# One-hot product buffer deepened from two slots to four, with the expert-id scratch halved and its phase-one and sample tenants rehomed

A Trainium2 kernel in raw Bass, reviewed for correctness before it was run.

## The reference

~~~python
import jax, jax.numpy as jnp
from jax import lax
import numpy as np
D_MODEL = 1024
BATCH = 1
SEQ = 1024
DEPTH = 1
DEC_BATCH = 8
DEC_SEQ = 8
PAST_LEN = 8192
PAGE_SIZE = 128
RET_HEADS = 8
RET_DK = 64
RET_DV = D_MODEL // RET_HEADS
RET_CHUNK = 128
ROPE_BASE = 10000.0
LRU_WIDTH = D_MODEL
LRU_BLOCKS = 16
LRU_BW = LRU_WIDTH // LRU_BLOCKS
CONV_W = 4
LRU_C = 8.0
PEER_HEADS = 8
PEER_NKEYS = 128
PEER_N = PEER_NKEYS * PEER_NKEYS
PEER_DKEY = 256
PEER_HALF = PEER_DKEY // 2
PEER_TOPK = 16
PEER_BLOCK = 128
Q_W = RET_HEADS * RET_DK
V_W = RET_HEADS * RET_DV
IN_WIDTH = 2 * Q_W + 2 * V_W + 2 * LRU_WIDTH + 2 * D_MODEL
EPS = 1e-6
kernel_name = "hybrid_retention_rglru_peer_adaln_step"
F32 = jnp.float32
def rmsnorm(x, w):
    xf = x.astype(F32)
    y = xf * lax.rsqrt(jnp.mean(xf * xf, axis=-1, keepdims=True) + EPS)
    return (y * w.astype(F32)).astype(x.dtype)
def rope(t, pos):
    half = t.shape[-1] // 2
    inv = jnp.power(ROPE_BASE, -jnp.arange(half, dtype=F32) / half)
    ang = pos.astype(F32)[:, None] * inv[None, :]
    cos = jnp.cos(ang)[None, :, None, :]
    sin = jnp.sin(ang)[None, :, None, :]
    t1 = t[..., :half].astype(F32)
    t2 = t[..., half:].astype(F32)
    return jnp.concatenate([t1 * cos - t2 * sin, t1 * sin + t2 * cos], axis=-1)
def retention(q, k, v, S0):
    B, L, H, _ = q.shape
    dv = v.shape[-1]
    C = RET_CHUNK if L % RET_CHUNK == 0 else L
    nc = L // C
    log_g = jnp.log1p(-jnp.exp2(-5.0 - jnp.arange(H, dtype=F32)))
    idx = jnp.arange(C, dtype=F32)
    diff = idx[:, None] - idx[None, :]
    mask = jnp.where(diff[None] >= 0, jnp.exp(jnp.maximum(diff, 0.0)[None] * log_g[:, None, None]), 0.0)
    xi = jnp.exp((idx[:, None] + 1.0) * log_g[None, :])
    zeta = jnp.exp((C - 1.0 - idx[:, None]) * log_g[None, :])
    g_chunk = jnp.exp(C * log_g)
    def to_chunks(t):
        return t.astype(F32).reshape(B, nc, C, H, t.shape[-1]).transpose(1, 0, 2, 3, 4)
    def step(S, inp):
        qc, kc, vc = inp
        scores = jnp.einsum('bnhd,bmhd->bhnm', qc, kc) * mask
        o = (jnp.einsum('bhnm,bmhv->bnhv', scores, vc)
             + jnp.einsum('bnhd,bhdv->bnhv', qc, S) * xi[None, :, :, None])
        S = S * g_chunk[None, :, None, None] + jnp.einsum('bmhd,bmhv->bhdv', kc * zeta[None, :, :, None], vc)
        return S, o
    S, o = lax.scan(step, S0.astype(F32), (to_chunks(q), to_chunks(k), to_chunks(v)))
    o = o.transpose(1, 0, 2, 3, 4).reshape(B, L, H, dv)
    return o, S
def head_groupnorm(o, w):
    B, L = o.shape[:2]
    mean = jnp.mean(o, axis=-1, keepdims=True)
    var = jnp.mean(jnp.square(o - mean), axis=-1, keepdims=True)
    y = (o - mean) * lax.rsqrt(var + EPS)
    return y.reshape(B, L, -1) * w.astype(F32)
def causal_conv(x, buf, w, b):
    L = x.shape[1]
    xp = jnp.concatenate([buf.astype(x.dtype), x], axis=1)
    y = b + sum(xp[:, j:j + L] * w[j] for j in range(CONV_W))
    return y, xp[:, L:]
def rg_lru(xl, h0, w_a, b_a, w_x, b_x, lam):
    B, L, W = xl.shape
    xb = xl.reshape(B, L, LRU_BLOCKS, LRU_BW)
    r = jax.nn.sigmoid(jnp.einsum('blnd,nde->blne', xb, w_a).reshape(B, L, W) + b_a)
    i = jax.nn.sigmoid(jnp.einsum('blnd,nde->blne', xb, w_x).reshape(B, L, W) + b_x)
    log_a = (-LRU_C * jax.nn.softplus(-lam.astype(F32))) * r.astype(F32)
    a = jnp.exp(log_a)
    mult = jnp.sqrt(-jnp.expm1(2.0 * log_a))
    bterm = mult * (i * xl).astype(F32)
    bterm = bterm.at[:, 0].add(a[:, 0] * h0.astype(F32))
    def combine(e1, e2):
        a1, b1 = e1
        a2, b2 = e2
        return a1 * a2, a2 * b1 + b2
    _, h = lax.associative_scan(combine, (a, bterm), axis=1)
    return h.astype(xl.dtype), h[:, -1]
def peer(x, w_q, k1, k2, u_tab, v_tab):
    B, L, D = x.shape
    T = B * L
    xf = x.reshape(T, D)
    q = (xf @ w_q).reshape(T, PEER_HEADS, PEER_DKEY)
    s1 = jnp.einsum('thd,nd->thn', q[..., :PEER_HALF], k1).astype(F32)
    s2 = jnp.einsum('thd,nd->thn', q[..., PEER_HALF:], k2).astype(F32)
    v1, i1 = lax.top_k(s1, PEER_TOPK)
    v2, i2 = lax.top_k(s2, PEER_TOPK)
    cand = (v1[..., :, None] + v2[..., None, :]).reshape(T, PEER_HEADS, PEER_TOPK * PEER_TOPK)
    sc, pidx = lax.top_k(cand, PEER_TOPK)
    e1 = jnp.take_along_axis(i1, pidx // PEER_TOPK, axis=-1)
    e2 = jnp.take_along_axis(i2, pidx % PEER_TOPK, axis=-1)
    n_sel = PEER_HEADS * PEER_TOPK
    expert = (e1 * PEER_NKEYS + e2).reshape(T, n_sel)
    g = jax.nn.softmax(sc, axis=-1).reshape(T, n_sel).astype(x.dtype)
    n_blk = -(-T // PEER_BLOCK)
    pad = n_blk * PEER_BLOCK - T
    if pad > 0:
        xf = jnp.pad(xf, ((0, pad), (0, 0)))
        expert = jnp.pad(expert, ((0, pad), (0, 0)))
        g = jnp.pad(g, ((0, pad), (0, 0)))
    def blk(args):
        xb, eb, gb = args
        act = jax.nn.gelu(jnp.einsum('td,tkd->tk', xb, u_tab[eb]))
        return jnp.einsum('tk,tkd->td', gb * act, v_tab[eb])
    out = lax.map(blk, (xf.reshape(n_blk, PEER_BLOCK, D),
                        expert.reshape(n_blk, PEER_BLOCK, n_sel),
                        g.reshape(n_blk, PEER_BLOCK, n_sel)))
    return out.reshape(n_blk * PEER_BLOCK, D)[:T].reshape(B, L, D)
def layer(x, c, S0, h0, conv0, pos_offset, w_ada, b_ada, norm1_w, w_in, ret_gn_w, conv_w, conv_b,
          lru_wa, lru_ba, lru_wx, lru_bx, lru_lambda, w_out, norm2_w, peer_wq, peer_k1, peer_k2,
          peer_u, peer_v):
    B, L, _ = x.shape
    mod = jax.nn.silu(c) @ w_ada + b_ada
    sh1, sc1, g1, sh2, sc2, g2 = jnp.split(mod[:, None, :], 6, axis=-1)
    hn = rmsnorm(x, norm1_w) * (1.0 + sc1) + sh1
    proj = hn @ w_in
    widths = [Q_W, Q_W, V_W, V_W, LRU_WIDTH, LRU_WIDTH, D_MODEL, D_MODEL]
    points, acc = [], 0
    for wdt in widths[:-1]:
        acc += wdt
        points.append(acc)
    q, k, v, g_ret, x_lru, g_lru, gate_a, gate_b = jnp.split(proj, points, axis=-1)
    pos = jnp.arange(L, dtype=jnp.int32) + pos_offset
    q = rope(q.reshape(B, L, RET_HEADS, RET_DK), pos)
    k = rope(k.reshape(B, L, RET_HEADS, RET_DK), pos) * (RET_DK ** -0.5)
    o, S = retention(q, k, v.reshape(B, L, RET_HEADS, RET_DV), S0)
    ret_out = jax.nn.silu(g_ret) * head_groupnorm(o, ret_gn_w).astype(x.dtype)
    xl, conv_new = causal_conv(x_lru, conv0, conv_w, conv_b)
    hseq, h_last = rg_lru(xl, h0, lru_wa, lru_ba, lru_wx, lru_bx, lru_lambda)
    lru_out = hseq * jax.nn.gelu(g_lru)
    merged = jax.nn.sigmoid(gate_a) * ret_out + jax.nn.sigmoid(gate_b) * lru_out
    x = x + g1 * (merged @ w_out)
    hn2 = rmsnorm(x, norm2_w) * (1.0 + sc2) + sh2
    x = x + g2 * peer(hn2, peer_wq, peer_k1, peer_k2, peer_u, peer_v)
    return x, S, h_last, conv_new
def run_group(x, c, S0, h0, conv0, pos_offset, layer_weights, final_norm_w):
    Ss, hs, cs = [], [], []
    for l in range(DEPTH):
        x, S, h, cb = layer(x, c, S0[l], h0[l], conv0[l], pos_offset, *[w[l] for w in layer_weights])
        Ss.append(S.astype(x.dtype))
        hs.append(h.astype(x.dtype))
        cs.append(cb.astype(x.dtype))
    return rmsnorm(x, final_norm_w), jnp.stack(Ss), jnp.stack(hs), jnp.stack(cs)
def setup_inputs(seed: int = 0) -> dict:
    key = jax.random.key(seed)
    ks = jax.random.split(key, 32)
    nrm = lambda k, shape, s: jax.random.normal(k, shape, F32) * s
    gain = lambda k, shape: 1.0 + 0.05 * jax.random.normal(k, shape, F32)
    a0 = jax.random.uniform(ks[17], (DEPTH, LRU_WIDTH), F32, minval=0.9, maxval=0.999)
    return {
        "x_prompt": nrm(ks[0], (BATCH, SEQ, D_MODEL), 1.0),
        "x_sample": nrm(ks[1], (DEC_BATCH, DEC_SEQ, D_MODEL), 1.0),
        "c_prompt": nrm(ks[2], (BATCH, D_MODEL), 1.0),
        "c_sample": nrm(ks[3], (DEC_BATCH, D_MODEL), 1.0),
        "state_ret": nrm(ks[4], (DEPTH, DEC_BATCH, RET_HEADS, RET_DK, RET_DV), 0.5),
        "state_lru": nrm(ks[5], (DEPTH, DEC_BATCH, LRU_WIDTH), 0.5),
        "state_conv": nrm(ks[6], (DEPTH, DEC_BATCH, CONV_W - 1, LRU_WIDTH), 1.0),
        "w_ada": nrm(ks[7], (DEPTH, D_MODEL, 6 * D_MODEL), 0.5 * D_MODEL ** -0.5),
        "b_ada": nrm(ks[8], (DEPTH, 6 * D_MODEL), 0.01),
        "norm1_w": gain(ks[9], (DEPTH, D_MODEL)),
        "w_in": nrm(ks[10], (DEPTH, D_MODEL, IN_WIDTH), D_MODEL ** -0.5),
        "ret_gn_w": gain(ks[11], (DEPTH, V_W)),
        "conv_w": nrm(ks[12], (DEPTH, CONV_W, LRU_WIDTH), CONV_W ** -0.5),
        "conv_b": nrm(ks[13], (DEPTH, LRU_WIDTH), 0.01),
        "lru_wa": nrm(ks[14], (DEPTH, LRU_BLOCKS, LRU_BW, LRU_BW), LRU_BW ** -0.5),
        "lru_ba": nrm(ks[15], (DEPTH, LRU_WIDTH), 0.01),
        "lru_wx": nrm(ks[16], (DEPTH, LRU_BLOCKS, LRU_BW, LRU_BW), LRU_BW ** -0.5),
        "lru_bx": nrm(ks[18], (DEPTH, LRU_WIDTH), 0.01),
        "lru_lambda": jnp.log(a0) - jnp.log1p(-a0),
        "w_out": nrm(ks[19], (DEPTH, D_MODEL, D_MODEL), D_MODEL ** -0.5),
        "norm2_w": gain(ks[20], (DEPTH, D_MODEL)),
        "peer_wq": nrm(ks[21], (DEPTH, D_MODEL, PEER_HEADS * PEER_DKEY), D_MODEL ** -0.5),
        "peer_k1": nrm(ks[22], (DEPTH, PEER_NKEYS, PEER_HALF), PEER_HALF ** -0.5),
        "peer_k2": nrm(ks[23], (DEPTH, PEER_NKEYS, PEER_HALF), PEER_HALF ** -0.5),
        "peer_u": nrm(ks[24], (DEPTH, PEER_N, D_MODEL), D_MODEL ** -0.5),
        "peer_v": nrm(ks[25], (DEPTH, PEER_N, D_MODEL), 1.0),
        "final_norm_w": gain(ks[26], (D_MODEL,)),
    }
def reference(x_prompt, x_sample, c_prompt, c_sample, state_ret, state_lru, state_conv, w_ada, b_ada,
              norm1_w, w_in, ret_gn_w, conv_w, conv_b, lru_wa, lru_ba, lru_wx, lru_bx, lru_lambda,
              w_out, norm2_w, peer_wq, peer_k1, peer_k2, peer_u, peer_v, final_norm_w):
    layer_weights = (w_ada, b_ada, norm1_w, w_in, ret_gn_w, conv_w, conv_b, lru_wa, lru_ba, lru_wx,
                     lru_bx, lru_lambda, w_out, norm2_w, peer_wq, peer_k1, peer_k2, peer_u, peer_v)
    dt = x_prompt.dtype
    S0_p = jnp.zeros((DEPTH, BATCH, RET_HEADS, RET_DK, RET_DV), dt)
    h0_p = jnp.zeros((DEPTH, BATCH, LRU_WIDTH), dt)
    conv0_p = jnp.zeros((DEPTH, BATCH, CONV_W - 1, LRU_WIDTH), dt)
    y_prompt, ret_prompt, lru_prompt, conv_prompt = run_group(
        x_prompt, c_prompt, S0_p, h0_p, conv0_p, 0, layer_weights, final_norm_w)
    y_sample, ret_sample, lru_sample, conv_sample = run_group(
        x_sample, c_sample, state_ret, state_lru, state_conv, PAST_LEN, layer_weights, final_norm_w)
    return (y_prompt, y_sample, ret_prompt, lru_prompt, conv_prompt, ret_sample, lru_sample, conv_sample)
_drawn_inputs = setup_inputs
def setup_inputs(seed=0):
    import zlib
    import numpy as np
    out = dict(_drawn_inputs(seed))
    spreads = {}
    factors = {'ret_gn_w': 3.738, 'lru_ba': 24.815, 'lru_bx': 8.0}
    for name, (base, spread) in spreads.items():
        noise = np.random.default_rng([zlib.crc32(name.encode()), seed]).standard_normal(out[name].shape)
        drawn = base * np.exp(spread * noise) if base else spread * noise
        out[name] = __import__('jax').numpy.asarray(drawn.astype(out[name].dtype))
    for name, factor in factors.items():
        out[name] = (out[name] * factor).astype(out[name].dtype)
    return out
~~~

## The kernel before

This version passed the check below.

Parts that the change does not touch are left out, as marked.

~~~python
import math
from contextlib import ExitStack
import numpy as np
import concourse.bass as bass
from concourse import mybir
F32 = mybir.dt.float32
U32 = mybir.dt.uint32
BF16 = mybir.dt.bfloat16
ALU = mybir.AluOpType
ACT = mybir.ActivationFunctionType
AX = mybir.AxisListType.X
P = 128
D = 1024
KC = D // P
SEQ = 1024
NB, NS = 8, 8
TS = NB * NS
T = SEQ + TS
NT = SEQ // P + 1
TPAD = NT * P
H = 8
DK = 64
CONV = 4
HIST = CONV - 1
FIRST = 2 * P
LATER = SEQ - FIRST
TA = FIRST + TS
CW = DK + DK + P
TOPK = 16
NKEY = 128
EPS = 1e-6
PAST = 8192
CUT = LATER // 2
BANK = 512
STAIRS = ((0, 1, 16, 0), (1, 1, 8, 16), (2, 2, 5, 24), (4, 4, 3, 34), (8, 8, 1, 46))
NCAND = 54
ID_STEP = 2 * NKEY * NKEY
ADA_W = 512
ADA_CH = ADA_W // P
COLS = 4
ROWS = 32 * (COLS - 1) + 1 + NB
NSLAB = 6 * D // ADA_W
EARLY = (2, 3, 0, 1)
NMOD = 6 * KC
SH1, SC1, G1, SH2, SC2, G2 = 0, 8, 16, 24, 32, 40
V_N1, V_N2, V_GN, V_CB, V_CW, V_BA, V_BX, V_LAM, V_FN, NVEC = 0, 1, 2, 3, 4, 8, 9, 10, 11, 12
LOW = -3.0e38
GT = 2 * P
NGRP = SEQ // GT
SG = 0
XG = ((0, GT + TS), (GT + TS, GT), (2 * GT + TS, GT), (3 * GT + TS, GT))
PW = 2 * NKEY
HK = NKEY // 2
VB, SB, VD = 4, 4, 6
QB = P // SB
TURN_AT = 8
EB = 4
NSU = H // 2
NUNIT = NGRP * H + NSU
NDG = NGRP - 1
SAMPLE = NT - 1
NPIECE = 16
LOW_K = 3
LINKS = 13
TKU = 17
FIRST_Q, LAST_Q = -2, 4 * NDG - 3
TILES = (0, SAMPLE) + tuple(range(1, NT - 1))
SLOTS = 14
ORDER = (0, 1, 8, 2, 3, 4, 5, 6, 7)
def width(t):
    return TS if t == SAMPLE else P
def job_starts():
# ... lines 73 to 84 left out
AHEAD = 20
TAIL = DOT0[NT - 2] + P // 2 + AHEAD
SUM6, SUM7 = SUM0[NT - 3], SUM0[NT - 2]
WIDE, VW = TAIL + 24, 11
PE_FROM, NDIAG = SUM6 + P // 2 + AHEAD, 4
HALF_B, END_B = 160, 350
# ... lines 91 to 105 left out
ROW_USES = row_uses()
def stages():
# ... lines 108 to 116 left out
    return rows
def steps(row):
    _, n0, n1, m0, m1, count = row
    first, pieces = int(m0 * NPIECE), int((m1 - m0) * NPIECE)
# ... lines 121 to 188 left out
class Chain:
    def __init__(self, eng, sem):
        self.eng, self.sem, self.base, self.k, self.off = eng, sem, 0, 0, None
    def __call__(self, ins):
        self.k += 1
        ins.then_inc(self.sem, 1)
        at = self.base + self.k
        self.eng.wait_ge(self.sem, at if self.off is None else self.off + at)
    def loop(self, i, per):
        self.flat()
# ... lines 199 to 204 left out
def program(nc, I, O, S):
    ctx = ExitStack()
    def sem(name):
        return ctx.enter_context(nc.semaphore(name))
    def sb(c, name, shape, dt=F32):
        return c.enter_context(nc.sbuf_tensor(name, shape, dt))
    def bc(ap, axis, shape):
        return ap.unsqueeze(axis).broadcast_to(shape)
    def pslice(z, bank, n):
# ... lines 214 to 222 left out
    with ctx:
        vacc = ctx.enter_context(nc.psum_tensor("vacc", [P, KC, GT], F32))
        scat = [ctx.enter_context(nc.psum_tensor(f"scat{i}", [P, 512], F32)) for i in range(2)]
        tps = ctx.enter_context(nc.psum_tensor("tps", [P, 512], F32))
        nps = ctx.enter_context(nc.psum_tensor("nps", [P, 512], F32))
# ... lines 228 to 233 left out
        W = sb(ctx, "W", [P, NKEY, GT])
        flat = W[:, :, :].rearrange("p e t -> p (e t)")
        def carve(home, lo, shape):
            n = math.prod(shape[1:])
            ap = home[0:shape[0], lo:lo + n]
# ... lines 239 to 243 left out
        def early_tile(shape):
            lo, n = bump[0], math.prod(shape[1:])
            bump[0] += n
            assert bump[0] <= top[0]
            return carve(flat, lo, shape)
        fnw = sb(ctx, "fnw", [P, KC])
        g1T, sh2T, gain2, g2T = (sb(ctx, n, [P, KC, 1 + NB]) for n in ("g1T", "sh2T", "gain2", "g2T"))
# ... lines 251 to 253 left out
        epsb = sb(ctx, "epsb", [P, 1])
        fold = sb(ctx, "fold", [P, 1 + NB])
        rows = sb(ctx, "rows", [P, VD, D])
        vbuf = sb(ctx, "vbuf", [P, VB, D])
        htok = sb(ctx, "htok", [P, 2, D])
        eidx = sb(ctx, "eidx", [P, 2, 2, P], U32)
        gw = sb(ctx, "gw", [P, 2, 2, H, TOPK])
        scr = sb(ctx, "scr", [P, 2, 2 * PW])
        tvf = sb(ctx, "tvf", [P, 2, 2, 2, TOPK])
        tv = tvf[:, :, 0, :, :]
        ti = sb(ctx, "ti", [P, 2, 2, TOPK], U32)
        ccid = sb(ctx, "ccid", [P, 2, 2, NCAND])
        cand, cid = ccid[:, 0, :, :], ccid[:, 1, :, :]
        bp, bpf = sb(ctx, "bp", [P, 2, TOPK], U32), sb(ctx, "bpf", [P, 2, TOPK])
        place = sb(ctx, "place", [P, 2, TOPK])
        hot = sb(ctx, "hot", [P, 2, TOPK, NCAND])
        gsum = sb(ctx, "gsum", [P, 2 * H])
        iota4 = sb(ctx, "iota4", [P, NKEY, 2], BF16)
        oh2 = sb(ctx, "oh2", [P, 2, SB, NKEY], BF16)
        oh1 = sb(ctx, "oh1", [P, EB, SB // 2, HK, 2], BF16)
        oh1w = sb(ctx, "oh1w", [P, 2, 3, SB // 2, HK, 2], BF16)
        e1s, e2s = sb(ctx, "e1s", [P, GT], BF16), sb(ctx, "e2s", [P, GT])
        wpart = sb(ctx, "wpart", [P, GT // SB, 3, SB // 2, 2], BF16)
        x3 = sb(ctx, "x3", [P, KC, GT])
        sqb = sb(ctx, "sqb", [P, KC // 2, GT])
        rs4, rss = sb(ctx, "rs4", [P, GT]), sb(ctx, "rss", [P, TS])
        ef = sb(ctx, "ef", [P, 2, P])
        dots = [sb(ctx, f"dots{u}", [P, P]) for u in range(3)]
        sel = ef[:, 0, 0:TS]
        rows_, vbuf_, htok_ = (t[:, :, :].rearrange("p a b -> p (a b)") for t in (rows, vbuf, htok))
        hot_ = hot[:, :, :, :].rearrange("p t k n -> p (t k n)")
        x3_, sqb_ = (t[:, :, :].rearrange("p k t -> p (k t)") for t in (x3, sqb))
        scr_, ccid_ = scr[:, :, :].rearrange("p a b -> p (a b)"), ccid[:, :, :, :].rearrange("p w a b -> p (w a b)")
        gw_ = gw[:, :, :, :, :].rearrange("p a b h k -> p (a b h k)")
        hnB = early_tile([P, KC, LATER])
        wo = flat[:, bump[0]:bump[0] + KC * D].rearrange("p (k n) -> p k n", n=D)
        w_qkv = early_tile([P, KC, CW])
        w_part = [early_tile([P, KC, P]) for j in range(5)]
        wab = early_tile([P, 2, P])
        wo_rest = bump[0]
        bump[0] = KC * LATER + KC * D
        after_wo = bump[0]
        bump[0] = NKEY * GT - 3520
        top_wo = bump[0]
        rope_c, rope_s = early_tile([P, NT, DK]), early_tile([P, NT, DK])
        dmask, xi = early_tile([P, H, P]), early_tile([DK, H, P])
# ... lines 300 to 303 left out
        top[0] = top_wo
        hnA = carve(rows_, 0, [P, KC, FIRST + P])
        modT = carve(gw_, 0, [P, NMOD, 1 + NB])
        convo = carve(rs4, 0, [P, KC, (1 + NB) * HIST])
        lruo = carve(e2s, 0, [P, KC, 1 + NB])
        bada, scT = carve(ccid_, 0, [P, 48]), carve(ccid_, 2 * NCAND, [P, KC, 1 + NB])
        gain = carve(hot_, LATER, [P, KC, 1 + NB])
        rstdB = carve(sqb_, 0, [P, LATER])
# ... lines 312 to 314 left out
        S0, Sout = carve(htok_, 0, [P, NB // 2, P]), carve(htok_, 1024, [P, NB // 2, P])
        qxs = carve(scr_, 896, [P, TS])
        w_in_sems = [sem(f"w_in{j}") for j in range(6)]
        wab_in, wo_in, wab_clear = sem("wab_in"), sem("wo_in"), sem("wab_clear")
# ... lines 319 to 325 left out
            sp.dma_start(dst[:, :, :], src).then_inc(w_in_sems[j], 16)
        def wab_load(sp, f):
            for q in range(2):
                src = I["wax"][bass.ds(f, 1), 64 * q:64 * q + 64].rearrange("o p a e -> p (o a) e")
                sp.dma_start(wab[64 * q:64 * q + 64, :, 64 * q:64 * q + 64], src).then_inc(wab_in, 16)
        def s0_load(sp, f):
            src = I["state_ret"][bass.ds(f, 1)].rearrange("o p n -> p (o n)")
            sp.dma_start(S0[:, :, :].rearrange("p b v -> p (b v)"), src).then_inc(S0_in, 16)
        def slab_load(sp, f):
            src = I["w_ada"][:, bass.ds(f * ADA_W + len(EARLY) * ADA_W, ADA_W)].rearrange("(k p) n -> p k n", p=P)
            sp.dma_start(ada_late[:, :, :], src).then_inc(ada_in[0], 16)
        zA, zB = Half(True), Half(False)
        bump[0] = after_wo
        ada = [early_tile([P, KC, ADA_W]) for u in range(len(EARLY) - 1)] + [ada_late]
        row = [early_tile([ROWS, ADA_W]) for u in range(2)]
        cT = carve(hot_, LATER + 72, [P, KC, 1 + NB])
        lam = [carve(hot_, LATER + 144 + 8 * i, [P, KC]) for i in range(5)]
        sq = [carve(hot_, 0, [P, LATER]), carve(x3_, 0, [P, LATER])]
        rstdA = carve(x3_, LATER, [P, TA])
        tmp0 = carve(x3_, LATER + TA, [P, KC, TS])
        mod_ps, mod_read = sem("mod_ps"), sem("mod_read")
        act_done, row_ready, row_turned = sem("act_done"), sem("row_ready"), sem("row_turned")
        sq_ready, sq_used, ssum_ready, sd_ready = sem("sq_ready"), sem("sq_used"), sem("ssum_ready"), sem("sd_ready")
        ones_ready, u_ready, fold_ready = sem("ones_ready"), sem("u_ready"), sem("fold_ready")
        def slab_products(pe, bank, weights):
            for k in range(KC):
                at = 32 * (k % COLS)
                mm = pe.matmul(bank[at:at + 1 + NB, 0:ADA_W], scT[:, k, :], weights[:, k, :], start=(k < COLS), stop=(k >= KC - COLS))
            return mm
        def slab_columns(pe, bank, lo, rows4):
            for m in range(ADA_CH):
                mm = pe.matmul(bank[:, lo + m * 9:lo + (m + 1) * 9], rows4[:, m * P:(m + 1) * P], fold[0:ROWS, :], start=True, stop=True)
            return mm
        with nc.Block() as block:
            @block.sync
            def _(sp):
                def ada_load(i):
                    s = EARLY[i]
                    sp.dma_start(ada[i][:, :, :], I["w_ada"][:, s * ADA_W:(s + 1) * ADA_W].rearrange("(k p) n -> p k n", p=P)).then_inc(ada_in[i], 16)
                for dst, src in ((cT, "cT"), (vec, "vec"), (bada, "bada"), (ident, "ident")):
                    sp.dma_start(dst[:], I[src]).then_inc(small_in, 16)
                sp.dma_start(hnA[:, :, 0:TA], I["xT"][:, 0:TA].rearrange("(k p) t -> p k t", p=P)).then_inc(x_in[0], 16)
# ... lines 368 to 385 left out
            def _(act):
                act.wait_ge(small_in, 64)
                act.activation(scT, cT, ACT.Silu).then_inc(act_done, 1)
                al_(act.activation(lam[0], vec[:, V_LAM, :], ACT.Abs))
                act.activation(lam[1], lam[0], ACT.Exp, scale=-1.0).then_inc(act_done, 1)
                act.wait_ge(u_ready, 1)
                act.activation(lam[3], lam[2], ACT.Ln).then_inc(act_done, 1)
                def squares(x, n, lo):
                    act.wait_ge(x_in[lo // KC], 16)
# ... lines 395 to 398 left out
                def copy_row(i):
                    u = i % 2
                    act.wait_ge(mod_ps, i + 1)
                    if i >= 2:
                        act.wait_ge(row_turned, i - 1)
                    act.activation(row[u], R[u][0:ROWS, 0:ADA_W], ACT.Copy).then_inc(row_ready, 1)
                squares(hnA, TA, 0)
                act.wait_ge(ones_ready, 4)
# ... lines 407 to 412 left out
                act.activation(rstdB[:, 0:CUT], nps[:, 0:CUT], ACT.Sqrt, bias=epsb[:, 0:1], scale=1.0 / D).then_inc(sd_ready, 1)
                act.activation(rstdB[:, CUT:LATER], tps[:, 0:CUT], ACT.Sqrt, bias=epsb[:, 0:1], scale=1.0 / D).then_inc(sd_ready, 1)
                copy_row(2)
                copy_row(3)
# ... lines 417 to 421 left out
            def _(pe):
# ... lines 423 to 439 left out
                def turn(i):
# ... lines 441 to 444 left out
                    hold(pe)
                    slab_columns(pe, pk, u * 512, row[u]).then_inc(row_turned, 1)
                sums(zA, 0)
                pe.wait_ge(fold_ready, 3)
# ... lines 449 to 458 left out
            def _(v):
# ... lines 460 to 466 left out
                v.wait_ge(act_done, 2)
                v.tensor_scalar(lam[2], lam[1], 1.0, None, ALU.add).then_inc(u_ready, 1)
                v.wait_ge(u_ready, 1)
                dl_(v.tensor_scalar(lam[4], lam[2], -1.0, None, ALU.add))
# ... lines 471 to 485 left out
                def mod(i):
                    u, s = i % 2, EARLY[i] * ADA_CH
                    v.wait_ge(row_turned, i + 1)
                    v.tensor_tensor(modT[:, s:s + ADA_CH, :], pk[:, u * 512:u * 512 + 9 * ADA_CH].rearrange("p (m c) -> p m c", c=9),
                                    bc(bada[:, s:s + ADA_CH], 2, [P, ADA_CH, 9]), ALU.add).then_inc(mod_read, 1)
                mod(0)
                mod(1)
# ... lines 493 to 541 left out
        XW = KC * (GT + TS)
# ... lines 543 to 570 left out
        def mixed_high(pe, z, g):
            pe.wait_ge(mg_ready, z.base + H)
            pe.wait_ge(ada_in[0], 16 * (H + 1) + 16 * (g + 1))
            for m in range(KC):
                pe.matmul(vacc[:, m, :], wo[:, KC - 1, m * P:(m + 1) * P], z.osb[:, 0:GT], start=False, stop=True, skip_group_check=True).then_inc(o2_ready, 1)
            if g == SG:
                pe.wait_ge(var_free, z.base + H + 1)
# ... lines 578 to 750 left out
        def mix_tensor(pe, z, f, last):
# ... lines 752 to 820 left out
            def slab_turn():
                r = stage_wait()
                pe.wait_ge(slab_row, f + 1)
                hold(pe)
                slab_columns(pe, r, 0, z.row).then_inc(st_ready, 1)
            def outp(quad):
                r = stage_wait()
# ... lines 828 to 900 left out
        def mix_vector(v, z, f, fill):
# ... lines 902 to 992 left out
            if z.sample:
                r = stage()
                v.tensor_copy(z.row, r[0:ROWS, 0:ADA_W]).then_inc(slab_row, 1)
                v.wait_ge(slab_row, f + 1)
                v.sem_inc(st_free, 1)
# ... lines 998 to 1003 left out
                v.tensor_tensor(modT[:, bass.ds(f * ADA_CH + len(EARLY) * ADA_CH, ADA_CH), :], r[:, 0:9 * ADA_CH].rearrange("p (m c) -> p m c", c=9),
                                bc(bada[:, bass.ds(f * ADA_CH + len(EARLY) * ADA_CH, ADA_CH)], 2, [P, ADA_CH, 9]), ALU.add).then_inc(st_free, 1)
            v.wait_ge(gret_ready, f + (b + 1))
            v.wait_ge(ga_ready, f + (b + 1))
# ... lines 1008 to 1062 left out
        with nc.Block() as block:
# ... lines 1064 to 1092 left out
            def _(v):
# ... lines 1094 to 1105 left out
                dl_.flat()
                with v.Fori(0, H) as f:
                    dl_.loop(f, LINKS)
                    mix_vector(v, zA, f, lambda: None)
                dl_.end(H)
                v.wait_ge(st_free, zA.nst * H)
                v.tensor_copy(g1T[:, :, :], modT[:, G1:G1 + KC, :])
                v.tensor_copy(sh2T[:, :, :], modT[:, SH2:SH2 + KC, :])
                v.tensor_copy(g2T[:, :, :], modT[:, G2:G2 + KC, :])
                v.tensor_copy(fnw[:, :], vec[:, V_FN, :])
                v.scalar_tensor_tensor(gain2[:, :, :], modT[:, SC2:SC2 + KC, :], 1.0, bc(vec[:, V_N2, :], 2, [P, KC, 1 + NB]), ALU.add, ALU.mult)
        for ch in (al_, gl_):
            ch.flat()
        sc0 = vbuf[:, :, :].rearrange("p s (h n) -> p (s h) n", n=2 * PW)
        scst = [carve(sqb_, u * 2 * PW, [P, 2 * PW]) for u in range(2)]
        stg = [carve(x3_, u * D, [P, D]) for u in range(2)]
        xs, ps = (hot_[:, q * 512:(q + 1) * 512].rearrange("p (k t) -> p k t", t=TS) for q in range(2))
        ssc = vbuf[:, 0, :].rearrange("p (h n) -> p h n", n=PW)
        spare = scr[:, :, :].rearrange("p a b -> p (a b)")
        acc = {SAMPLE: htok[:, 0, :], NT - 3: htok[:, 1, :], NT - 2: htok[:, 0, :]}
        sidx = dots[2][:, TS:].bitcast(U32)
        done, read = placed()
        wq_in = [sem(f"wq_in{i}") for i in range(4)]
        hn_out, sp_out, sc_in = [sem(f"hn_out{i}") for i in range(2)], [sem(f"sp_out{i}") for i in range(2)], [sem(f"sc_in{i}") for i in range(2)]
        x2_out = sem("x2_out")
        x2_ready, sq_ready2, ssum2, sd2, hn2_ready = (sem(n) for n in ("x2_ready", "sq_ready2", "ssum2", "sd2", "hn2_ready"))
        scaled2, q_ps, qh_ready, s_ps, s_ready, tr_ready, tr_free = (sem(n) for n in ("scaled2", "q_ps", "qh_ready", "s_ps", "s_ready", "tr_ready", "tr_free"))
        tk, dk, idx_ready, max_ready, exp_ready = (sem(n) for n in ("tk", "dk", "idx_ready", "max_ready", "exp_ready"))
        landed = [sem(f"landed{i}") for i in range(VW)]
        row_of = [rows[:, i, :] for i in range(VD)] + [flat[:, i * D:(i + 1) * D] for i in range(VW - VD)]
        dg = oh2[:, :, :, :].rearrange("p a b k -> p (a b k)").bitcast(F32)
        dg_ready, dg_used, tw_ready = row_ready, row_turned, fold_ready
        DG0, TW0 = len(EARLY), 3
# ... lines 1139 to 1145 left out
        h_in, v_in = [sem("h_in0"), sem("h_in1")], [sem(f"v_in{i}") for i in range(VB)]
        used, v_used, gelu_ready, tr4_ready, picks_ready, oh_ready, sc_ps, w_evac, vacc_ready, ev_ready = (sem("s4_" + n) for n in (
            "used", "v_used", "gelu_ready", "tr4_ready", "picks_ready", "oh_ready", "sc_ps", "w_evac", "vacc_ready", "ev_ready"))
        x2g_in, sq4_ready, sums_ready, rs_ready, y_ready, y_out, ef_ready, acc_ready, oh2_ready, abs_ready, eq_ready = (sem("s4_" + n) for n in (
            "x2g_in", "sq4_ready", "sums_ready", "rs_ready", "y_ready", "y_out", "ef_ready", "acc_ready", "oh2_ready", "abs_ready", "eq_ready"))
        xs_in, sample_step = sem("s4_xs_in"), sem("s4_sample_step")
        TURNED, ADDED, SQUARED, SUMMED, ROOTED, SCALED = range(1, 7)
# ... lines 1153 to 1155 left out
        def dots_of(t):
            return dots[2] if t == SAMPLE else dots[t % 3]
        def batch0(i):
            return (i - FIRST_Q) * QB
        def quarter_place(i):
# ... lines 1161 to 1168 left out
        def unit_at(g, h):
            return h if g == 0 else H + h if g == NGRP else g * H + NSU + h
        def picks_slot(g):
            return 1 if g == NGRP else g % 2
        def direct(m):
# ... lines 1174 to 1198 left out
        HN_OUT = {2: 48, 3: 16, 4: 64, 5: 32, 6: 80, 7: 48, 8: 32}
        with nc.Block() as block:
            @block.sync
            def _(sp):
# ... lines 1203 to 1210 left out
                def h_load(t):
# ... lines 1212 to 1215 left out
                    else:
                        sp.wait_ge(used, SUM0[SAMPLE] if t == 2 else DOT0[t - 1])
                    sp.dma_start(htok[:, home, :], S["hn2"][t]).then_inc(h_in[home], 16)
                def v_stream(g, lo, hi):
                    with sp.Fori(lo, hi) as i:
                        for s in range(VB):
                            sp.wait_ge(v_used, g * NKEY + i * VB + (s + 1))
                            sp.dma_start(vbuf[:, s, :], I["peer_v"][bass.ds((i * VB + s) * P, P), :]).then_inc(v_in[s], 16)
                def x3_load(g):
                    c0 = XG[g][0]
# ... lines 1226 to 1276 left out
                for g in range(NDG):
# ... lines 1278 to 1281 left out
                    else:
                        sp.wait_ge(idx_ready, NUNIT)
                        sp.dma_start(spare, S["sums"]).then_inc(sum_out, 16)
                        sp.dma_start(xs, S["x2"][:, :, FIRST:TA].rearrange("k p t -> p k t")).then_inc(xs_in, 16)
                    if g:
                        v_stream(g, cut, end - 5)
# ... lines 1288 to 1294 left out
                sp.wait_ge(sample_step, SCALED)
                sp.dma_start(O["y"][:, :, SEQ:T].rearrange("k p t -> p k t"), xs).then_inc(xs_in, 16)
                y_store(NDG - 1)
                sp.wait_ge(y_out, NDG * 16)
# ... lines 1299 to 1308 left out
            def _(g):
                def gather(n):
# ... lines 1311 to 1313 left out
                    if kind == "dot" and col % TOPK == 0 and (t == SAMPLE or t % 2 == 0):
                        g.wait_ge(idx_ready, unit_at(NGRP if t == SAMPLE else t // 2, col // TOPK) + 1)
                    if kind == "sum" and t == SAMPLE and col == 0:
                        g.wait_ge(sidx_ready, 1)
                    if n == WIDE:
                        g.wait_ge(v_used, (NDG - 1) * NKEY + VB + HK)
                    before = ROW_USES[n][1]
                    if before is not None and on_pe(before):
# ... lines 1322 to 1353 left out
            def _(v):
                dl_(v.tensor_copy(iota4[:, :, :], bc(iota[:, :], 2, [P, NKEY, 2])))
                v.sem_inc(sc_ps, 2)
                def residual(g, between=None):
# ... lines 1358 to 1364 left out
                    if g == SG:
                        shp = [P, KC, NB, NS]
                        v.wait_ge(o2_ready, x2_end(g))
                        dl_(v.tensor_tensor(tmp2.rearrange("p k (b t) -> p k b t", t=NS), scat[0][:, :].rearrange("p (k b t) -> p k b t", k=KC, t=NS),
                                            bc(g1T[:, :, 1:1 + NB], 3, shp), ALU.mult))
                        v.tensor_tensor(x[:, :, GT:], x[:, :, GT:], tmp2, ALU.add).then_inc(x2_ready, 1)
                def scale(g):
# ... lines 1372 to 1374 left out
                    for k in range(KC):
                        v.scalar_tensor_tensor(o[:, k, 0:GT], x[:, k, 0:GT], gain2[:, k, 0:1], rstd2[:, 0:GT], ALU.mult, ALU.mult).then_inc(scaled2, 1)
                        if g == SG and k == 0:
                            shp = [P, KC, NB, NS]
                            t4, o4 = tmp2.rearrange("p k (b t) -> p k b t", t=NS), o[:, :, GT:].rearrange("p k (b t) -> p k b t", t=NS)
                            dl_(v.tensor_tensor(tmp2, x[:, :, GT:], bc(rstd2[:, GT:], 1, [P, KC, TS]), ALU.mult))
                            dl_(v.tensor_tensor(t4, t4, bc(gain2[:, :, 1:1 + NB], 3, shp), ALU.mult))
                            v.tensor_tensor(o4, t4, bc(sh2T[:, :, 1:1 + NB], 3, shp), ALU.add).then_inc(scaled2, 1)
                def pairs():
                    x, y = (tvf[:, u, :, :, :].rearrange("p w t k -> p (w t) k") for u in range(2))
                    for i0, ni, nj, p0 in STAIRS:
                        shp = [P, 4, ni, nj]
                        o = ccid[:, :, :, p0:p0 + ni * nj].rearrange("p w t (i j) -> p (w t) i j", j=nj)
                        ins = v.tensor_tensor(o, bc(x[:, :, i0:i0 + ni], 3, shp), bc(y[:, :, 0:nj], 2, shp), ALU.add)
                    return ins
                def ids(G, h, nt):
                    shp = [P, nt, TOPK, NCAND]
                    dl_(v.tensor_tensor(hot[:, 0:nt, :, :], bc(cid[:, 0:nt, :], 2, shp), bc(bpf[:, 0:nt, :], 3, shp), ALU.subtract))
                    with nc.allow_low_precision(reason="the smallest distance of each row is a whole number below 2**14"):
                        v.tensor_reduce(eidx[:, picks_slot(G), 0:nt, h * TOPK:(h + 1) * TOPK], hot[:, 0:nt, :, :], AX, ALU.min, apply_absolute_value=True).then_inc(idx_ready, 1)
                def soft_low(G):
                    n = 2 * H if G < NGRP else NSU
                    gv = gw[:, picks_slot(G), :, :, :].rearrange("p t h k -> p (t h) k")[:, 0:n, :]
                    dl_(v.tensor_copy(gsum[:, 0:n], gv[:, :, 0]))
                    v.tensor_tensor(gv, gv, bc(gsum[:, 0:n], 2, [P, n, TOPK]), ALU.subtract).then_inc(max_ready, 1)
                def soft_high(G):
                    n = 2 * H if G < NGRP else NSU
                    gv = gw[:, picks_slot(G), :, :, :].rearrange("p t h k -> p (t h) k")[:, 0:n, :]
                    v.wait_ge(exp_ready, softmax_at(G) + 1)
                    dl_(v.tensor_reduce(gsum[:, 0:n], gv, AX, ALU.add))
                    dl_(v.reciprocal(gsum[:, 0:n], gsum[:, 0:n]))
                    dl_(v.tensor_tensor(gv, gv, bc(gsum[:, 0:n], 2, [P, n, TOPK]), ALU.mult))
                def piece(x):
                    m, p = divmod(x, NPIECE)
                    G, h, nt = unit(m)
                    at = m * TKU
                    src = sc0[:, h, :] if G == 0 else ssc[:, h, :] if G == NGRP else scr[:, m % 2, :]
                    src = src.rearrange("p (t u n) -> p t u n", u=2, n=NKEY)
                    vals = gw[:, picks_slot(G), :, h, :]
                    if p < 10:
                        u, r = divmod(p, 5)
# ... lines 1416 to 1465 left out
                    elif p == 14:
                        v.wait_ge(tk, at + 16)
                        v.tensor_scalar(bpf[:, 0:nt, :], bp[:, 0:nt, :], float(ID_STEP), None, ALU.mult).then_inc(tk, 1)
                    else:
                        v.wait_ge(tk, at + 17)
# ... lines 1471 to 1473 left out
                def dot(n, t, c):
# ... lines 1475 to 1479 left out
                    elif c == 0:
                        v.wait_ge(h_in[home], 16 * (t // 2))
                    v.wait_ge(landed[s], landed_at(n))
                    v.tensor_tensor_reduce(row_of[s], row_of[s], htok[:, home, :], 1.0, 0.0, ALU.mult, ALU.add, dots_of(t)[:, c:c + 1]).then_inc(used, 1)
                def vrow(n, t, c):
                    s = row_slot(n)
# ... lines 1486 to 1514 left out
                def picks_high(t, bank=tps):
# ... lines 1516 to 1521 left out
                    for j in range(3):
                        part = wpart[:, u * QB:(u + 1) * QB, j, :, :].rearrange("p b a n -> p b (a n)")
                        d4 = d[:, :].rearrange("p (b n) -> p b n", n=SB)
                        ins = v.tensor_copy(part, d4)
                        if j < 2:
                            dl_(ins)
                            dl_(v.tensor_tensor(d4, d4, part, ALU.subtract))
                    ins.then_inc(picks_ready, 1)
                    v.wait_ge(picks_ready, t + 1)
                def tile_picks(t):
                    picks_low(t)
                    picks_high(t)
                def quarter(row):
                    i = row[0]
                    u, half = quarter_place(i)
                    for j, (pieces, cols) in enumerate(steps(row)):
                        b, h = batch0(i) + j, j % 2
                        if b == 6 * SB:
                            scale(3)
                        if j % EB == 0:
                            k = slice(u * P + j * SB, u * P + (j + EB) * SB)
                            shp = [P, EB * SB // 2, HK, 2]
                            if b:
                                v.wait_ge(oh_ready, b)
                            v.tensor_tensor(oh1[:, :, :, :, :].rearrange("p q a k n -> p (q a) k n"), bc(iota4[:, half * HK:(half + 1) * HK, :], 1, shp),
                                            bc(e1s[:, k].rearrange("p (a n) -> p a n", n=2), 2, shp), ALU.is_equal).then_inc(eq_ready, 1)
                            v.wait_ge(eq_ready, b // EB + 1)
                        v.wait_ge(sc_ps, b + 1)
                        shp = [P, 3, SB // 2, HK, 2]
                        v.tensor_tensor(oh1w[:, h, :, :, :, :], bc(oh1[:, j % EB, :, :, :], 1, shp), bc(wpart[:, u * QB + j, :, :, :], 3, shp), ALU.mult).then_inc(oh_ready, 1)
                        for x in pieces:
                            piece(x)
                        for n in cols:
                            do_job(n)
                        if i > 0 and i % 4 == 1:
                            if j == TURN_AT // 2:
                                soft_high(i // 4 + 1)
                                if i < LAST_Q:
                                    picks_low(i // 2 + 2)
                                else:
                                    dl_(tile_weights(i // 2 + 2))
                                    v.sem_inc(tw_ready, 1)
                            if j == TURN_AT + TURN_AT // 2 and i < LAST_Q:
# ... lines 1565 to 1600 left out
                def sample_sums():
# ... lines 1602 to 1604 left out
                    dl_(v.tensor_tensor(ps.rearrange("p k (b t) -> p k b t", t=NS), a4, bc(g2T[:, :, 1:1 + NB], 3, [P, KC, NB, NS]), ALU.mult))
                    v.tensor_tensor(xs, xs, ps, ALU.add).then_inc(sample_step, 1)
                def sample_norm():
                    v.wait_ge(sample_step, ROOTED)
                    dl_(v.reciprocal(rss[:, :], rss[:, :]))
                    dl_(v.tensor_tensor(xs, xs, bc(rss[:, :], 1, [P, KC, TS]), ALU.mult))
                    v.tensor_tensor(xs, xs, bc(fnw[:, :], 2, [P, KC, TS]), ALU.mult).then_inc(sample_step, 1)
                def mixed_step(at):
                    for x in at[0]:
# ... lines 1614 to 1630 left out
                for half in range(2):
                    if half:
                        v.wait_ge(idx_ready, H + NSU)
                        v.tensor_copy(sidx, eidx[:, 1, 0, 0:TS]).then_inc(sidx_ready, 1)
                    slots = steps(plan[2 + half])
                    for f in range(half * H // 2, (half + 1) * H // 2):
# ... lines 1637 to 1695 left out
            def _(act):
# ... lines 1697 to 1764 left out
                def hot2(b0, u, i, q):
                    b, h = b0 + i * VB + q, q % 2
                    act.wait_ge(sc_ps, b + 1)
                    act.wait_ge(oh2_ready, b + 1)
                    for n in range(SB):
# ... lines 1770 to 1772 left out
                    act.wait_ge(abs_ready, b + 1)
                    act.activation(oh2[:, h, :, :], oh2[:, h, :, :], ACT.Relu, bias=ones[:, 0:1], scale=-1.0).then_inc(oh2_ready, 1)
                def evacuate(b0, u, half, i, q, banks=scat):
                    act.wait_ge(sc_ps, b0 + i * VB + (q + 3))
                    act.activation(W[:, half * HK:(half + 1) * HK, bass.ds(i * (VB * SB) + (u * P + q * SB), SB)],
                                   banks[q % 2][:, 0:SB * HK].rearrange("p (t e) -> p e t", t=SB), ACT.Copy).then_inc(w_evac, 1)
                def quarter(i, between=None):
                    u, half = quarter_place(i)
# ... lines 1781 to 1905 left out
                act.wait_ge(sample_step, ADDED)
                act.activation(sqb[:, 0:2, :].rearrange("p a t -> p (a t)"), hot_[:, 0:512], ACT.Square).then_inc(sample_step, 1)
                diagonals(PE_FROM, PE_FROM + 3 * NDIAG)
                act.wait_ge(sample_step, SUMMED)
# ... lines 1910 to 1921 left out
            def _(pe):
# ... lines 1923 to 1978 left out
                def turn(t, bank=tps):
                    pe.wait_ge(ef_ready, t + 1)
                    if t:
                        pe.wait_ge(picks_ready, t)
                    hold(pe)
                    for w, src in enumerate((dots[t % 3][:, :], ef[:, 0, :], ef[:, 1, :])):
                        mm = pe.transpose(bank[:, w * P:(w + 1) * P], src, ident[:, :])
                    mm.then_inc(tr4_ready, 1)
                def batch(b, q, banks=scat):
                    h = q % 2
                    pe.wait_ge(oh_ready, b + 1)
                    pe.wait_ge(oh2_ready, b + 2)
                    pe.wait_ge(w_evac, b + 1)
                    for n in range(SB):
                        for j in range(3):
                            mm = pe.matmul(banks[h][:, n * HK:(n + 1) * HK], oh2[:, h, n, :], oh1w[:, h, j, n // 2, :, n % 2], start=(j == 0), stop=(j == 2), skip_group_check=True)
                    mm.then_inc(sc_ps, 1)
                def quarter(i4, scattering, inside=None):
                    g, q4 = divmod(i4, 4)
                    def block_steps(i, clear):
                        for s in range(VB):
                            pe.wait_ge(v_in[s], g * (16 * NKEY // VB) + i * 16 + (q4 * (16 * QB // VB) + 16))
                            e1 = slice(s, s + 1) if clear else bass.ds(i * VB + (q4 * QB + s), 1)
                            for k in range(KC):
                                if clear and s == 0 and g and k % 2 == 0:
                                    pe.wait_ge(ev_ready, 4 * g + k // 2 - 3)
                                mm = pe.matmul(vacc[:, k, :], vbuf[:, s, k * P:(k + 1) * P], W[:, e1, :].rearrange("p o t -> p (o t)"),
                                               start=(clear and s == 0 and k % 2 == 0), stop=False, skip_group_check=True)
                            mm.then_inc(v_used, 1)
                            if scattering:
                                batch(batch0(i4) + i * VB + s, s)
                    lo = 0
                    if q4 == 0:
                        block_steps(0, True)
                        lo = 1
                    if inside is not None:
                        hold(pe)
                        with pe.Fori(lo, TURN_AT // VB) as i:
                            block_steps(i, False)
                        lo = TURN_AT // VB
# ... lines 2019 to 2103 left out
                for g in range(NDG):
                    last = g == NDG - 1
                    pe.wait_ge(w_evac, batch0(4 * g) + 2)
                    quarter(4 * g, True)
                    if g:
                        sums(g - 1, 0)
                    quarter(4 * g + 1, True, inside=None if last else lambda: turn(2 * g + 2))
                    if g:
                        sums(g - 1, 1)
                    pe.wait_ge(w_evac, batch0(4 * g + 2) + 2)
                    quarter(4 * g + 2, not last)
                    if not last:
# ... lines 2116 to 2138 left out
OUTS = {
# ... lines 2140 to 2142 left out
SCRATCH = {"mga": (KC, P, TA), "mgb": (KC, P, LATER), "st": (H, DK, P), "x2": (KC, P, T), "hn2": (NT, P, D), "sc": (NUNIT - H, P, 2 * PW), "sums": (P, D)}
def kernel(**inputs):
# ... lines 2145 to 2172 left out
    I = {k: nc.dram_tensor(f"in_{k}", v.shape, F32, kind="ExternalInput").ap() for k, v in arrays.items()}
    O = {k: nc.dram_tensor(f"out_{k}", s, F32, kind="ExternalOutput").ap() for k, s in OUTS.items()}
    S = {k: nc.dram_tensor(f"scratch_{k}", s, F32, kind="Internal").ap() for k, s in SCRATCH.items()}
# ... lines 2176 to 2185 left out
~~~

## The change

The vector engine builds the weighted one-hot operand `oh1w` that the tensor engine multiplies in each scatter batch. A ring of `RING = 4` slots lets it run up to four batches ahead instead of two, so the two engines stall on each other less. The SBUF for this comes from `hot`, which now holds one token tile at a time while `ids` loops over the tiles of a unit. The small tensors that lived in the upper part of `hot` (`cT`, `lam`, `ps`) move to `tvf`, `scr` and `vbuf`.

~~~diff
--- before.py
+++ after.py
@@ -53,8 +53,9 @@
 HK = NKEY // 2
 VB, SB, VD = 4, 4, 6
 QB = P // SB
 TURN_AT = 8
+RING = 4
 EB = 4
 NSU = H // 2
 NUNIT = NGRP * H + NSU
 NDG = NGRP - 1
@@ -265,14 +266,14 @@
         ccid = sb(ctx, "ccid", [P, 2, 2, NCAND])
         cand, cid = ccid[:, 0, :, :], ccid[:, 1, :, :]
         bp, bpf = sb(ctx, "bp", [P, 2, TOPK], U32), sb(ctx, "bpf", [P, 2, TOPK])
         place = sb(ctx, "place", [P, 2, TOPK])
-        hot = sb(ctx, "hot", [P, 2, TOPK, NCAND])
+        hot = sb(ctx, "hot", [P, TOPK, NCAND])
         gsum = sb(ctx, "gsum", [P, 2 * H])
         iota4 = sb(ctx, "iota4", [P, NKEY, 2], BF16)
         oh2 = sb(ctx, "oh2", [P, 2, SB, NKEY], BF16)
         oh1 = sb(ctx, "oh1", [P, EB, SB // 2, HK, 2], BF16)
-        oh1w = sb(ctx, "oh1w", [P, 2, 3, SB // 2, HK, 2], BF16)
+        oh1w = sb(ctx, "oh1w", [P, RING, 3, SB // 2, HK, 2], BF16)
         e1s, e2s = sb(ctx, "e1s", [P, GT], BF16), sb(ctx, "e2s", [P, GT])
         wpart = sb(ctx, "wpart", [P, GT // SB, 3, SB // 2, 2], BF16)
         x3 = sb(ctx, "x3", [P, KC, GT])
         sqb = sb(ctx, "sqb", [P, KC // 2, GT])
@@ -280,9 +281,10 @@
         ef = sb(ctx, "ef", [P, 2, P])
         dots = [sb(ctx, f"dots{u}", [P, P]) for u in range(3)]
         sel = ef[:, 0, 0:TS]
         rows_, vbuf_, htok_ = (t[:, :, :].rearrange("p a b -> p (a b)") for t in (rows, vbuf, htok))
-        hot_ = hot[:, :, :, :].rearrange("p t k n -> p (t k n)")
+        hot_ = hot[:, :, :].rearrange("p k n -> p (k n)")
+        tvf_ = tvf[:, :, :, :, :].rearrange("p u w t k -> p (u w t k)")
         x3_, sqb_ = (t[:, :, :].rearrange("p k t -> p (k t)") for t in (x3, sqb))
         scr_, ccid_ = scr[:, :, :].rearrange("p a b -> p (a b)"), ccid[:, :, :, :].rearrange("p w a b -> p (w a b)")
         gw_ = gw[:, :, :, :, :].rearrange("p a b h k -> p (a b h k)")
         hnB = early_tile([P, KC, LATER])
@@ -337,10 +339,10 @@
         zA, zB = Half(True), Half(False)
         bump[0] = after_wo
         ada = [early_tile([P, KC, ADA_W]) for u in range(len(EARLY) - 1)] + [ada_late]
         row = [early_tile([ROWS, ADA_W]) for u in range(2)]
-        cT = carve(hot_, LATER + 72, [P, KC, 1 + NB])
-        lam = [carve(hot_, LATER + 144 + 8 * i, [P, KC]) for i in range(5)]
+        cT = carve(tvf_, 0, [P, KC, 1 + NB])
+        lam = [carve(scr_, 832 + 8 * i, [P, KC]) for i in range(5)]
         sq = [carve(hot_, 0, [P, LATER]), carve(x3_, 0, [P, LATER])]
         rstdA = carve(x3_, LATER, [P, TA])
         tmp0 = carve(x3_, LATER + TA, [P, KC, TS])
         mod_ps, mod_read = sem("mod_ps"), sem("mod_read")
@@ -1118,9 +1120,9 @@
             ch.flat()
         sc0 = vbuf[:, :, :].rearrange("p s (h n) -> p (s h) n", n=2 * PW)
         scst = [carve(sqb_, u * 2 * PW, [P, 2 * PW]) for u in range(2)]
         stg = [carve(x3_, u * D, [P, D]) for u in range(2)]
-        xs, ps = (hot_[:, q * 512:(q + 1) * 512].rearrange("p (k t) -> p k t", t=TS) for q in range(2))
+        xs, ps = (home.rearrange("p (k t) -> p k t", t=TS) for home in (hot_[:, 0:512], vbuf[:, 0, 0:512]))
         ssc = vbuf[:, 0, :].rearrange("p (h n) -> p h n", n=PW)
         spare = scr[:, :, :].rearrange("p a b -> p (a b)")
         acc = {SAMPLE: htok[:, 0, :], NT - 3: htok[:, 1, :], NT - 2: htok[:, 0, :]}
         sidx = dots[2][:, TS:].bitcast(U32)
@@ -1387,12 +1389,14 @@
                         o = ccid[:, :, :, p0:p0 + ni * nj].rearrange("p w t (i j) -> p (w t) i j", j=nj)
                         ins = v.tensor_tensor(o, bc(x[:, :, i0:i0 + ni], 3, shp), bc(y[:, :, 0:nj], 2, shp), ALU.add)
                     return ins
                 def ids(G, h, nt):
-                    shp = [P, nt, TOPK, NCAND]
-                    dl_(v.tensor_tensor(hot[:, 0:nt, :, :], bc(cid[:, 0:nt, :], 2, shp), bc(bpf[:, 0:nt, :], 3, shp), ALU.subtract))
-                    with nc.allow_low_precision(reason="the smallest distance of each row is a whole number below 2**14"):
-                        v.tensor_reduce(eidx[:, picks_slot(G), 0:nt, h * TOPK:(h + 1) * TOPK], hot[:, 0:nt, :, :], AX, ALU.min, apply_absolute_value=True).then_inc(idx_ready, 1)
+                    shp = [P, TOPK, NCAND]
+                    for t in range(nt):
+                        dl_(v.tensor_tensor(hot[:, :, :], bc(cid[:, t, :], 1, shp), bc(bpf[:, t, :], 2, shp), ALU.subtract))
+                        with nc.allow_low_precision(reason="the smallest distance of each row is a whole number below 2**14"):
+                            ins = v.tensor_reduce(eidx[:, picks_slot(G), t, h * TOPK:(h + 1) * TOPK], hot[:, :, :], AX, ALU.min, apply_absolute_value=True)
+                    ins.then_inc(idx_ready, 1)
                 def soft_low(G):
                     n = 2 * H if G < NGRP else NSU
                     gv = gw[:, picks_slot(G), :, :, :].rearrange("p t h k -> p (t h) k")[:, 0:n, :]
                     dl_(v.tensor_copy(gsum[:, 0:n], gv[:, :, 0]))
@@ -1534,9 +1538,9 @@
                 def quarter(row):
                     i = row[0]
                     u, half = quarter_place(i)
                     for j, (pieces, cols) in enumerate(steps(row)):
-                        b, h = batch0(i) + j, j % 2
+                        b, h = batch0(i) + j, j % RING
                         if b == 6 * SB:
                             scale(3)
                         if j % EB == 0:
                             k = slice(u * P + j * SB, u * P + (j + EB) * SB)
@@ -1545,9 +1549,10 @@
                                 v.wait_ge(oh_ready, b)
                             v.tensor_tensor(oh1[:, :, :, :, :].rearrange("p q a k n -> p (q a) k n"), bc(iota4[:, half * HK:(half + 1) * HK, :], 1, shp),
                                             bc(e1s[:, k].rearrange("p (a n) -> p a n", n=2), 2, shp), ALU.is_equal).then_inc(eq_ready, 1)
                             v.wait_ge(eq_ready, b // EB + 1)
-                        v.wait_ge(sc_ps, b + 1)
+                        if b >= RING:
+                            v.wait_ge(sc_ps, b + 3 - RING)
                         shp = [P, 3, SB // 2, HK, 2]
                         v.tensor_tensor(oh1w[:, h, :, :, :, :], bc(oh1[:, j % EB, :, :, :], 1, shp), bc(wpart[:, u * QB + j, :, :, :], 3, shp), ALU.mult).then_inc(oh_ready, 1)
                         for x in pieces:
                             piece(x)
@@ -1990,9 +1995,9 @@
                     pe.wait_ge(oh2_ready, b + 2)
                     pe.wait_ge(w_evac, b + 1)
                     for n in range(SB):
                         for j in range(3):
-                            mm = pe.matmul(banks[h][:, n * HK:(n + 1) * HK], oh2[:, h, n, :], oh1w[:, h, j, n // 2, :, n % 2], start=(j == 0), stop=(j == 2), skip_group_check=True)
+                            mm = pe.matmul(banks[h][:, n * HK:(n + 1) * HK], oh2[:, h, n, :], oh1w[:, q % RING, j, n // 2, :, n % 2], start=(j == 0), stop=(j == 2), skip_group_check=True)
                     mm.then_inc(sc_ps, 1)
                 def quarter(i4, scattering, inside=None):
                     g, q4 = divmod(i4, 4)
                     def block_steps(i, clear):
~~~

## The check

The check is the build for the chip, then a run in the instruction-level simulator with its race detector on. The run must end, and the outputs must be finite and agree with the reference within bounds. The ways it can end:

A. it passes
B. a data race: two accesses to the same memory (SBUF, PSUM or DRAM) that nothing orders, a PSUM bank conflict among them
C. a semaphore race: a wait that different increments can meet, or an increment or clear that is not ordered with a wait and can change what the wait sees
D. deadlock or hang: instructions wait on each other for ever, whether the build finds the cycle, the simulator stops, or the run times out
E. NaN or inf turns up in an output or on the way
F. wrong values: finite, but they differ from the reference by more than the check allows
G. a read of memory that was never written or still holds another tile's data, or an access out of bounds
H. the build refuses the kernel: no space, an operand or instruction that the hardware rules do not allow, or a check of the builder such as low-precision accumulation
I. the chip stops the program with an error

## The review, before the run

**Space.** One `oh1w` slot is 3·2·64·2 bf16, or 1536 bytes, so four slots add 3072 bytes per partition. `hot` shrinks from 6912 to 3456 bytes. The total falls by 384 bytes, so the build should have room.

**Ring counts.** `v.sem_inc(sc_ps, 2)` gives sc_ps = 2 + finished batches. The new wait `v.wait_ge(sc_ps, b + 3 - RING)` is sc_ps ≥ b−1, so b−3 batches have finished, which are 0 to b−4. Slot b%4 was last read by batch b−4, so this is exact. Batches 0 to 3 meet fresh slots and need no wait. `QB` is 32, so j%4 equals b%4. In `block_steps` the PE passes q = s in 0..3, and `q % RING` picks the same slot. The PE still waits `oh_ready` ≥ b+1. `oh2` and the scat banks keep their two-deep parity with unchanged `w_evac` and ACT waits. The vector waits only became weaker, so no new cycle appears.

**Run-ahead.** The picks for tile 2 come in quarter 1 at j = 4 and about j = 12. By j = 12 (b = 108), batches through 104 are finished, and quarter 0 ended at batch 95. The old `e2s` readers are therefore still ordered. `oh1` keeps its own waits on `oh_ready` and `eq_ready`.

**Rehomed tensors.** `sq[0]` takes 0..768 and `gain` 768..840 of the 864 words in `hot_`. `cT` takes 72 of 128 words in `tvf_`. `lam` takes 832..872 in `scr_`, below `qxs` at 896; other tenants of `scr_` are not shown. `ps` now lies in `vbuf[:, 0, 0:512]`, a stream slot. That is safe if the sample fold on the PE (`TURNED`) follows the last `v_stream` use. The deciding PE lines are left out, so some risk remains.

**Shapes in `ids`.** `cid[:, t, :]` broadcast on axis 1 and `bpf[:, t, :]` on axis 2 both give [P,16,54]. The reduce gives [P,16], which matches the `eidx` slice. The low-precision guard still covers the U32 output. `idx_ready` still rises once per unit, on the last reduce. The earlier reduce is covered by in-order completion, as in `pairs`. The extra `dl_` steps are counted by the chain in unrolled code. Values are unchanged.

**Least trusted place: reuse of `hot` inside `ids`.** With nt = 2 the vector queue is:
1. subtract for t=0 writes `hot`, and `dl_` waits for it;
2. `tensor_reduce` for t=0 reads `hot`, with no increment and no wait;
3. subtract for t=1 writes all of `hot` again.

Nothing waits for step 2 before step 3. The `dl_` on step 3 waits after the write was issued, and the `dl_` on step 1 ended before the read began. Before the change the two tiles had separate halves of `hot`, and a later unit was separated by many `tk` waits.

It is a write after a read on one engine, and hardware order probably protects the data. The Trainium skill's VectorE page warns that the pipeline drain is not a data-visibility fence, though the failure it measures is read-after-write.

The kernel's own practice is stricter. Before overwriting `oh1`, which only the vector engine reads, `quarter` issues `v.wait_ge(oh_ready, b)` on the vector engine's own earlier reads. That wait has no visible purpose except this same kind of hazard. No unguarded same-engine overwrite of this kind is visible elsewhere. A detector that wants a semaphore between conflicting accesses would report `hot` at the first two-tile unit. Wrapping the reduce in `dl_` for t=0 would close it.

The opposite outcome requires the detector to accept in-order write-after-read on one engine.

Chances: A 0.29, B 0.61, C 0.02, D 0.02, E 0.01, F 0.02, G 0.02, H 0.01, I 0.00.

Forecast: B.

## The result

The version failed with a data race.

~~~text
RaceCondition: Single-core race (core 0)
WRITE(hot) without proper synchronization with prior op READ(hot) which is DVE instruction #486, but this WRITE is only synchronized with DVE instructions through #485.
Prior Instruction I-8144 : DVE TensorReduce wait:S[dve_chain]>=128 out=[dt.uint32@eidx_set:[[512, 128], [1, 16]]] in=[dt.float32@hot_set:[[864, 128], [54, 16], [1, 54]]] op=AluOpType.min axis=AxisListType.X apply_absolute_value=True 
Current Instruction I-8145 : DVE TensorTensor out=[dt.float32@hot_set:[[864, 128], [1, 864]]] in=[dt.float32@ccid_set+162:[[216, 128], [0, 16], [1, 54]], dt.float32@bpf_set+16:[[32, 128], [1, 16], [0, 54]]] op=AluOpType.subtract  update:S[dve_chain]++1
~~~

## The repair

A later version passed the same check. Against the failing version:

~~~diff
--- before.py
+++ after.py
@@ -1389,19 +1389,22 @@
                         o = ccid[:, :, :, p0:p0 + ni * nj].rearrange("p w t (i j) -> p (w t) i j", j=nj)
                         ins = v.tensor_tensor(o, bc(x[:, :, i0:i0 + ni], 3, shp), bc(y[:, :, 0:nj], 2, shp), ALU.add)
                     return ins
                 def ids(G, h, nt):
                     shp = [P, TOPK, NCAND]
                     for t in range(nt):
                         dl_(v.tensor_tensor(hot[:, :, :], bc(cid[:, t, :], 1, shp), bc(bpf[:, t, :], 2, shp), ALU.subtract))
                         with nc.allow_low_precision(reason="the smallest distance of each row is a whole number below 2**14"):
                             ins = v.tensor_reduce(eidx[:, picks_slot(G), t, h * TOPK:(h + 1) * TOPK], hot[:, :, :], AX, ALU.min, apply_absolute_value=True)
-                    ins.then_inc(idx_ready, 1)
+                        if t < nt - 1:
+                            dl_(ins)
+                        else:
+                            ins.then_inc(idx_ready, 1)
                 def soft_low(G):
                     n = 2 * H if G < NGRP else NSU
                     gv = gw[:, picks_slot(G), :, :, :].rearrange("p t h k -> p (t h) k")[:, 0:n, :]
                     dl_(v.tensor_copy(gsum[:, 0:n], gv[:, :, 0]))
                     v.tensor_tensor(gv, gv, bc(gsum[:, 0:n], 2, [P, n, TOPK]), ALU.subtract).then_inc(max_ready, 1)
                 def soft_high(G):
                     n = 2 * H if G < NGRP else NSU
                     gv = gw[:, picks_slot(G), :, :, :].rearrange("p t h k -> p (t h) k")[:, 0:n, :]
                     v.wait_ge(exp_ready, softmax_at(G) + 1)
~~~

## Why

The fault is in the rewritten `ids`. `hot` went from `[P, 2, TOPK, NCAND]` to `[P, TOPK, NCAND]`, so the two token tiles of a unit now take turns in one buffer inside `for t in range(nt)`. The only link of the vector chain in that loop is on the subtract:

`dl_(v.tensor_tensor(hot[:, :, :], bc(cid[:, t, :], 1, shp), bc(bpf[:, t, :], 2, shp), ALU.subtract))`

`dl_` adds an increment to the instruction and then makes the engine wait for it. The reduce that follows reads all of `hot`, and for t=0 it carries no increment. `ins.then_inc(idx_ready, 1)` stands after the loop and reaches only the last reduce.

The order with nt = 2 is:
1. Subtract t=0 writes `hot`, and its `dl_` wait follows.
2. Reduce t=0 reads `hot`. It signals nothing.
3. Subtract t=1 overwrites `hot`. No wait stands between steps 2 and 3.

The message matches this step by step. The prior instruction is the TensorReduce that waits `S[dve_chain]>=128`, which is the wait left by the subtract before it. Its output starts at `eidx` offset 0, which means slot 0, t=0, h=0. The current instruction reads `ccid_set+162` and `bpf_set+16`. In `ccid`, `cid` starts at 2·54 = 108, and one tile further is 162. In `bpf`, the second tile starts at 16. So the current instruction is the t=1 subtract. It is synchronised "through #485", while the reader is #486, which is one instruction short.

In the version before, one subtract filled both halves of `hot` and one reduce read them, so a unit never overwrote its own scratch. The next overwrite belonged to a later unit, with waits on `tk` in between. The smaller buffer moved that reuse inside the unit and left the wait behind.

The repair adds `if t < nt - 1: dl_(ins)`. The t=0 reduce now increments the chain, and the vector engine waits for that value before the t=1 subtract. This orders the read before the write with a real completion signal, so it removes the unordered pair rather than hiding it from the check.

The `else: ins.then_inc(idx_ready, 1)` branch keeps one `idx_ready` increment per unit, as before. It is bookkeeping for moving the increment into the loop, not part of the cure. With nt = 1 the behaviour is unchanged.

The repair leaves everything else alone: the four-slot `oh1w` ring, the wait `sc_ps >= b + 3 - RING`, the slot `q % RING` on the tensor engine, and the new homes of `cT`, `lam` and `ps`. The repaired version passes with these in place, so in that run none of them fails the check.

The `eidx` offset alone does not tell group 0 from group 2, since both use slot 0. No run shows what values the racing version would have produced.

## On a chip

Nothing shown settles it. The Trainium skill's VectorE page says the pipeline drain is not a data-visibility fence, but the stale data it measures between unsynchronised Vector instructions comes from reads after writes, whereas this is a write after a read on one in-order queue. Harm on a chip is therefore neither demonstrated nor ruled out; what is shown is the checker's objection.

## The review in hindsight

The review was right, and it named the exact pair: the t=0 `tensor_reduce` and the t=1 subtract on `hot`. The deciding step was to list the vector queue for nt = 2 and note that the reduce has "no increment and no wait", while one `dl_` wait ended before the read began and the other comes only after the overwrite was issued.

It then compared this with the kernel's own practice, `v.wait_ge(oh_ready, b)` before `oh1` is overwritten. There the vector engine waits for its own earlier reads although it is the only reader. That was the evidence in the code that same-engine order is not relied on.

Its proposed fix, `dl_` around the t=0 reduce, is what the repair does. Nothing contradicts its ring arithmetic for `sc_ps` or its reading of the new homes of `cT`, `lam` and `ps`: the repaired version passes with those lines unchanged.

It left 0.29 on a pass because the detector's rule for in-order write after read was unknown to it. The run answers that: the detector demands a completion wait for this pair too.

## What to carry to other kernels

When a scratch buffer is shrunk and a loop now reuses it, list each write and each read of it and look, between each read and the next write, for a wait that cannot pass before that read completes, or, when both are compute instructions of one engine, for such a wait or an explicit drain. A wait attached to the write does not cover the read that follows it. When several instructions replace one, check that an intermediate one whose input is overwritten before the last one is covered by a signal that the overwrite waits for, or by an explicit drain; a signal on the last one comes too late for this.
